# A change to a kernel

A Trainium2 kernel in Tile. Each change is traced through the code before it is run; then its result is given, and at the end why.

## The inputs

From the reference program:

~~~python
D_MODEL = 1024
BATCH = 1
SEQ = 256
DEPTH = 1
CHUNK = 64
D_CONV = D_MODEL
CONV_WIDTH = 31
D_SGU = D_MODEL
SGU_BLOCK = 128
SGU_GROUPS = 8
SGU_GROUP_DIM = D_SGU // SGU_GROUPS
D_IN = 2 * D_CONV + 2 * D_SGU + 2 * D_MODEL
SPLITS = (D_CONV, 2 * D_CONV, 2 * D_CONV + 2 * D_SGU, 2 * D_CONV + 2 * D_SGU + D_MODEL)
N_EXPERTS = 32
TOP_K = 4
D_EXPERT = D_MODEL
SWIGLU_LIMIT = 7.0
SWIGLU_ALPHA = 1.702
MOE_BLOCK = 128
LN_EPS = 1e-5
DEEPNORM_ALPHA = float((2 * DEPTH) ** 0.25)
DEEPNORM_BETA = float((8 * DEPTH) ** -0.25)
RET_WIDTH = D_MODEL
RET_HEADS = 8
RET_HEAD_DIM = RET_WIDTH // RET_HEADS
RET_CHUNK = 128
ROPE_BASE = 10000.0
LRU_WIDTH = D_MODEL
LRU_BLOCKS = 8
LRU_BLOCK_DIM = LRU_WIDTH // LRU_BLOCKS
LRU_C = 8.0
CONV_WIDTH_2 = 4
MIX_WIDTH = RET_WIDTH + LRU_WIDTH
IN_SPLITS = (RET_WIDTH, 2 * RET_WIDTH, 3 * RET_WIDTH, 4 * RET_WIDTH, 4 * RET_WIDTH + LRU_WIDTH)
IN_WIDTH = 4 * RET_WIDTH + 2 * LRU_WIDTH
NORM_EPS = 1e-6
DEPTH_3 = 2
N_MIXERS = 2
def setup_inputs(seed=0):
    out = dict(first_inputs(seed))
    for name, value in second_inputs(seed + 1).items():
        if name != "x":
            out[name + "_2"] = value
    for name, value in third_inputs(seed + 2).items():
        if name != "x":
            out[name + "_3"] = value
    return out
def setup_inputs(seed=0):
    import zlib
    import numpy as np
    out = dict(_drawn_inputs(seed))
    spreads = {}
    factors = {'b_in': 6.262,
     'conv_b': 8.0,
     'ln_a_g': 7.749,
     'ln_a_b': 8.0,
     'b_a': 8.0,
     'ln_v_g': 8.0,
     'ln_v_b': 8.0,
     'b_s': 4.489,
     'b_b': 8.0,
     'b_out': 3.607,
     'b_router': 7.708,
     'b_gu': 5.667,
     'b_dn': 8.0,
     'conv_b_2': 2.85,
     'gate_a_b_2': 33.825,
     'gate_x_b_2': 8.0,
     'gla_norm_3': 5.39,
     'gla_head_gain_3': 37.019,
     's5_norm_3': 48.888,
     's5_lam_re_3': 64.0,
     's5_lam_im_3': 32.232,
     's5_log_dt_3': 32.832,
     's5_b_re_3': 45.808,
     's5_b_im_3': 45.088,
     's5_c_re_3': 44.368,
     's5_c_im_3': 45.592,
     's5_b_glu_3': 59.282,
     'final_norm_3': 30.79}
    for name, (base, spread) in spreads.items():
        noise = np.random.default_rng([zlib.crc32(name.encode()), seed]).standard_normal(out[name].shape)
        drawn = base * np.exp(spread * noise) if base else spread * noise
        out[name] = __import__('jax').numpy.asarray(drawn.astype(out[name].dtype))
    for name, factor in factors.items():
        out[name] = (out[name] * factor).astype(out[name].dtype)
    return out
~~~

## The kernel

This version passes the check below. Parts that the changes do not touch are left out, as marked.

~~~python
import math
from contextlib import ExitStack
import numpy as np
import concourse.bass as bass
import concourse.tile as tile
from concourse import mybir
from concourse.masks import make_identity
F32 = mybir.dt.float32
F32R = mybir.dt.float32r
BF16 = mybir.dt.bfloat16
I32 = mybir.dt.int32
U32 = mybir.dt.uint32
# ... lines 13 to 17 left out
P = 128
T = 256
D = 1024
NE = 32
# ... lines 22 to 28 left out
ORDER += [_q[_c].pop(0) for _c in "ccba" * 5 + "cba" * 2 + "bccc"]
# ... lines 30 to 45 left out
class Stream:
    def __init__(self, K, ctx, name, plan, nw, nh, side, wp=None):
        self.K, self.plan, self.nw, self.ahead = K, plan, nw, nh - 1
        self.wp = wp or ctx.enter_context(K.tc.tile_pool(name=f"wp_{name}", bufs=nw, side=side, reuse_waits="tile"))
        self.hl = ctx.enter_context(K.tc.tile_pool(name=f"hl_{name}", bufs=nh, side=side, reuse_waits="tile"))
        self.tiles, self.used = [], 0
# ... lines 52 to 55 left out
    def extend(self, ctx, n, side):
        pool = ctx.enter_context(self.K.tc.tile_pool(name="wp_more", bufs=n, side=side, reuse_waits="tile"))
        self.more = pool, n, len(self.tiles)
        self.nw += n
    def pool(self):
        if self.more is not None:
# ... lines 62 to 64 left out
        return self.wp
    def load(self, most=1 << 20):
        K, plan = self.K, self.plan
        while len(self.tiles) < min(len(plan), most) and len(self.tiles) < self.used + self.nw:
            ent = plan[len(self.tiles)]
            t = self.pool().tile([P, 4, 512], F32, tag="w", name="wt")
# ... lines 71 to 79 left out
            self.tiles.append(t)
# ... lines 81 to 89 left out
    def split(self, into=None):
# ... lines 91 to 103 left out
        if into is None:
# ... lines 105 to 108 left out
        with K.tc.issue_after(K.hi_after) if K.hi_after is not None else ExitStack():
            nc.scalar.activation(hi, w[:, k0:k0 + 2], AF.Copy)
        e = K.lo_engine()
        with K.tc.issue_after(K.lo_after[e is nc.gpsimd]) if K.lo_after is not None else ExitStack():
            e.tensor_sub(lo, w[:, k0:k0 + 2], hi.bitcast(F32))
        self.parts.append((hi, lo))
# ... lines 115 to 122 left out
    def step(self):
        while len(self.parts) <= self.ahead and self.split():
            pass
        return self.parts.pop(0)
class Kern:
    def __init__(self, tc, I, out):
        self.tc, self.nc, self.I, self.out = tc, tc.nc, I, out
# ... lines 130 to 150 left out
    def background(self, gen, n):
        item = [gen, n, 0]
        self.bg.append(item)
        return item
    def setup(self, ctx):
        tc, nc, I = self.tc, self.nc, self.I
        self.cst = ctx.enter_context(tc.tile_pool(name="cst", bufs=1))
        self.sm = ctx.enter_context(tc.tile_pool(name="sm", bufs=2))
        self.dr = ctx.enter_context(tc.tile_pool(name="dr", bufs=1, space=DRAM))
        self.pd = ctx.enter_context(tc.tile_pool(name="pd", bufs=4, space=PSUM))
        self.px = ctx.enter_context(tc.tile_pool(name="px", bufs=4, space=PSUM))
# ... lines 162 to 174 left out
    def V(self, name, i=None):
        o, n = PV[name]
        if i is None:
            return self.pv[:, o:o + n]
        return self.pv[:, o + i:o + i + 1]
    def act_pool(self, ctx, name, bufs, nb4, side):
        self.ap = ctx.enter_context(self.tc.tile_pool(name=f"ap_{name}", bufs=4, side=side, reuse_waits="tile"))
# ... lines 182 to 185 left out
    def stream(self, ctx, name, plan, nw, nh, side, wp=None):
        self.ws = Stream(self, ctx, name, plan, nw, nh, side, wp)
# ... lines 188 to 235 left out
    def rstd(self, var, eps, scale=None, n=1, r=None):
        nc = self.nc
        if r is None:
# ... lines 239 to 241 left out
        if scale is None:
# ... lines 243 to 245 left out
        if r is None:
# ... lines 247 to 284 left out
    def bcast(self, src_row, n=D, name="bc", tag=None, pool=None, eng=None, bufs=None):
        if pool is None:
# ... lines 287 to 296 left out
    def to_T_part(self, xn, xh, xl, g, ka, kb):
        nc = self.nc
        for k in range(ka, kb, 2):
# ... lines 300 to 303 left out
            for q in range(2):
                kk = k + q
                oh, ol = xh[:, kk], xl[:, kk]
                gg = g(kk) if g is not None else 1.0
                nc.scalar.activation(oh, ps[:, q], AF.Copy, scale=gg)
                if g is None:
                    nc.vector.tensor_sub(ol, ps[:, q], oh.bitcast(F32))
                else:
                    nc.vector.scalar_tensor_tensor(ol, ps[:, q], gg, oh.bitcast(F32), op0=ALU.mult, op1=ALU.subtract)
# ... lines 313 to 316 left out
    def block1(self, ctx):
        nc, I = self.nc, self.I
# ... lines 319 to 329 left out
        for e in dense(wi, 6, 7, 4, 5, 8, 9, 10, 11):
            plan += [e, rest.pop(0)]
        plan += dense(I["w_b"], 0, 1) + dense(I["w_a"], 0, 1) + dense(I["w_out"], 0, 1)
        self.stream(ctx, "block1", plan, 9, 3, "left", self.wp)
# ... lines 334 to 377 left out
        def mod_unit(r, k, w):
# ... lines 379 to 383 left out
            if k == 7:
# ... lines 385 to 387 left out
                m2 = self.modT2.rearrange("p (g q) -> p g q", q=4)
                if r == 1:
                    nc.vector.tensor_copy(m2[:, 0:2], src[:, 2:4])
                else:
                    nc.vector.tensor_scalar(m2[:, 2:4], src[:, 0:2], 1.0, None, op0=ALU.add)
# ... lines 393 to 597 left out
        nc, I, rt = self.nc, self.I, self.rt
# ... lines 599 to 603 left out
        self.w1 = rt.tile([P, 8, NE], F32, name="w1")
# ... lines 605 to 646 left out
        r = self.rstd(mv[:, 1:2], LN_EPS, r=rt.tile([P, 1], F32, name=f"r1{t}"))
        self.s1[t] = mv, r
        if t == 0:
            nc.gpsimd.tensor_mul(nb, nb, r)
            o = x[:, t, hs[1]]
            nc.scalar.activation(o, rr[:, t, hs[1]], AF.Identity, scale=r, bias=nb)
            nc.gpsimd.tensor_mul(o, o, p1g[:, hs[1]])
            nc.gpsimd.tensor_add(o, o, p1b[:, hs[1]])
        for h in vec:
            nc.vector.scalar_tensor_tensor(x[:, t, hs[h]], rr[:, t, hs[h]], mv[:, 0:1], p1g[:, hs[h]],
                                           op0=ALU.subtract, op1=ALU.mult)
        for h in vec:
            nc.vector.scalar_tensor_tensor(x[:, t, hs[h]], x[:, t, hs[h]], r, p1b[:, hs[h]], op0=ALU.mult, op1=ALU.add)
        def stats(t):
            s2 = self.sm.tile([P, 2, 6], F32, tag="bst2", name="bst2")
            for h in range(2):
                nc.vector.bn_stats(s2[:, h], x[:, t, hs[h]])
            mv = rt.tile([P, 2], F32, name=f"mv2{t}")
            self.last_stats = nc.vector.bn_aggr(mv, s2.rearrange("p a b -> p (a b)"))
            self.s2[t] = mv, self.rstd(mv[:, 1:2], LN_EPS, r=rt.tile([P, 1], F32, name=f"r2{t}"))
        if t:
            with self.tc.issue_after(aggr.ins):
                stats(0)
            stats(1)
    def keep_warm(self, n, ins=None):
        with self.tc.issue_after(ins) if ins is not None else ExitStack():
            pw = self.pd.tile([P, P], F32, tag="pd", name="warm")
            for _ in range(n):
                self.nc.tensor.matmul(pw, self.ident, self.ident, start=True, stop=True)
    def logits(self, rrT):
        nc, rt = self.nc, self.rt
        pl = self.px.tile([P, 2, P], F32, tag="px", name="pl")
        for t in range(2):
            for h in range(2):
                for j in range(4):
                    k = 4 * h + j
                    nc.tensor.matmul(pl[32 * j:32 * j + 32, t], self.w1[:, k], rrT[:, k, t * P:(t + 1) * P],
                                     start=h == 0, stop=h == 1)
        part = self.ap.tile([P, 2, P], F32, tag="tv", name="part")
        lg = self.lg = rt.tile([P, 2, NE], F32, name="lg")
        p2 = self.px.tile([P, 2, NE], F32, tag="px", name="pl2")
        for t in range(2):
            nc.scalar.activation(part[:, t], pl[:, t], AF.Copy)
            mm = nc.tensor.matmul(p2[:, t], part[:, t], self.id4, start=True, stop=True)
        self.keep_warm(28, mm.ins)
        tm = rt.tile([P, 2, NE], F32, name="ltm")
        for t in range(2):
            m1, r1 = self.s1[t]
            o = lg[:, t]
            co = rt.tile([P, 1], F32, name=f"co{t}")
            nc.gpsimd.tensor_mul(co, m1[:, 0:1], r1)
            nc.gpsimd.tensor_scalar(tm[:, t], self.rc[:, 0], co, None, op0=ALU.mult)
            nc.gpsimd.tensor_sub(tm[:, t], self.rc[:, 1], tm[:, t])
            nc.scalar.activation(o, p2[:, t], AF.Copy, scale=r1)
            nc.gpsimd.tensor_add(o, o, tm[:, t])
        for t in range(2):
            m2, r2 = self.s2[t]
            o = lg[:, t]
            nc.vector.scalar_tensor_tensor(o, self.rc[:, 2], m2[:, 0:1], o, op0=ALU.mult, op1=ALU.add)
            nc.vector.scalar_tensor_tensor(o, o, r2, self.rc[:, 3], op0=ALU.mult, op1=ALU.add)
    def ln_pair(self, src, st, dst=None):
        nc = self.nc
        dst = src if dst is None else dst
        mv = self.sm.tile([P, 2, 2], F32, tag="bmv2", name="bmv2")
        for t in range(2):
            nc.vector.bn_aggr(mv[:, t], st[t].rearrange("p a b -> p (a b)"))
        r = self.rstd(mv[:, :, 1], LN_EPS, n=2)
        nm = self.sm.tile([P, 1], F32, tag="nmr", name="nmr")
        nc.vector.scalar_tensor_tensor(nm, mv[:, 1, 0:1], -1.0, r[:, 1:2], op0=ALU.mult, op1=ALU.mult)
        nc.scalar.activation(dst[:, 1], src[:, 1], AF.Identity, scale=r[:, 1:2], bias=nm)
        nc.vector.tensor_scalar(dst[:, 0], src[:, 0], mv[:, 0, 0:1], r[:, 0:1], op0=ALU.subtract, op1=ALU.mult)
    def moe(self, ctx):
        tc, nc, I = self.tc, self.nc, self.I
        yp = ctx.enter_context(tc.tile_pool(name="moey", bufs=1, side="right", reuse_waits="tile"))
        y = yp.tile([P, 2, D], F32, name="y")
        bg = y[0:NE].rearrange("p t n -> p (t n)")
        nc.sync.dma_start(bg, I["b_gu"])
        mp = ctx.enter_context(tc.tile_pool(name="moe", bufs=1, side="right", reuse_waits="tile"))
        m2 = ctx.enter_context(tc.tile_pool(name="moe2", bufs=2, side="right", reuse_waits="tile"))
        ml = ctx.enter_context(tc.tile_pool(name="moel", bufs=1, side="left", reuse_waits="tile"))
# ... lines 727 to 743 stand in the diff
            for q in range(parts):
                nc.sync.dma_start(w[:, :, q * m:(q + 1) * m], ap[:, :, q * m:(q + 1) * m])
            return w
        def weights(src, p0=None, p1=None):
            gu, dn = src(I["w_gu"]), src(I["w_dn"])
            return [unit(gu[k:k + 1].rearrange("a p n -> p a n"), 2048, p0) for k in range(8)], \
                lambda: [unit(dn[k], 1024, p1, 2 if p1 and k == 3 else 1) for k in range(4)]
        tg0, dn0 = weights(lambda a: a[0])
        h2 = mp.tile([P, 2, D], F32, name="h2")
        for t in range(2):
            mv, r = self.s2[t]
            nb = self.sm.tile([P, 1], F32, tag="nmr", name="nmr")
            nc.gpsimd.tensor_mul(nb, mv[:, 0:1], r)
            nc.gpsimd.tensor_scalar(nb, nb, -1.0, None, op0=ALU.mult)
            nc.scalar.activation(h2[:, t], x1[:, t], AF.Identity, scale=r, bias=nb)
        def transposed(t):
            o = m2.tile([P, 8, P], F32, tag="xg", name="h2T")
            for k0 in range(0, 8, 4):
                ps = self.px.tile([P, 4, P], F32, tag="px", name="tp")
                for q in range(4):
                    nc.tensor.transpose(ps[:, q], h2[:, t, (k0 + q) * P:(k0 + q + 1) * P], self.ident)
                for q in range(4):
                    modulate(o[:, k0 + q], ps[:, q], k0 + q, k0)
            return o
        def modulate(o, i, k, dve):
            if dve:
                nc.vector.tensor_scalar(o, i, sc2(k), sh2(k), op0=ALU.mult, op1=ALU.add)
            else:
                nc.scalar.activation(o, i, AF.Identity, scale=sc2(k), bias=sh2(k))
        bgu = mp.tile([3 * NE, 2 * E1], BF16, name="bgu")
        iot, icol, tri, keyb, capr, lg = self.iot, self.icol, self.tri, self.keyb, self.capr, self.lg
        ex = mp.tile([P, 2, 4], F32, name="ex")
        nm = mp.tile([P, 2], F32, name="nm")
        sme = mp.tile([P, 2], F32, name="sme")
        for t in range(2):
# ... lines 779 to 790 stand in the diff
        nc.tensor.matmul(pp[:, 1], tri, A[:, 1], start=False, stop=True)
        nc.vector.scalar_tensor_tensor(PW[:, 0], pp, 1.0, A, op0=ALU.add, op1=ALU.mult)
# ... lines 793 to 799 stand in the diff
            n = 4
            for k0 in range(0, 8, n):
                pg = self.px.tile([P, n, M], F32, tag="px", name="pg")
                for k in range(n):
                    for t in range(2):
                        nc.tensor.matmul(pg[:, k], h2[:, t, (k0 + k) * P:(k0 + k + 1) * P], oh[:, t, :M],
                                         start=t == 0, stop=t == 1)
                for k in range(n):
# ... lines 808 to 814 stand in the diff
                                        op0=ALU.is_equal, op1=ALU.mult)
            pt = self.px.tile([P, 2, P], F32, tag="px", name="pcw")
            for t in range(2):
                nc.tensor.transpose(pt[:, t], cw[:, t], self.ident)
            cT = m2.tile([P, 2, P], F32, tag="cT", name="cT")
            nc.scalar.activation(cT, pt, AF.Copy)
            return cT
        def cls(r):
            for r0, r1, cp in CLASSES:
                if r0 <= r < r1:
                    return P // cp
        pc = self.px.tile([NE, NE + 1], F32, tag="px", name="pc")
        for t in range(2):
            nc.tensor.matmul(pc[:, 0:NE], self.ones[:, 0:NE], A[:, t], start=t == 0, stop=t == 1)
        for t in range(2):
            mm = nc.tensor.matmul(pc[:, NE:], A[:, t], self.ones[:, 0:1], start=t == 0, stop=t == 1)
        self.keep_warm(6, mm.ins)
        cnt = mp.tile([NE, NE + 1], F32, name="cnt")
        nc.vector.tensor_copy(cnt, pc)
        key = mp.tile([NE, NE + 1], F32, name="key")
        nc.vector.scalar_tensor_tensor(key, cnt, 64.0, keyb, op0=ALU.mult, op1=ALU.add)
        gt = mp.tile([NE, NE], F32, name="gt")
        rank = mp.tile([NE, 1], F32, name="rank")
        nc.vector.tensor_scalar(gt, key[:, 0:NE], key[:, NE:], None, op0=ALU.is_gt)
        nc.vector.tensor_reduce(rank, gt, axis=AX.X, op=ALU.add)
        R = mp.tile([NE, NE], F32, name="R")
        nc.vector.tensor_scalar(R, iot[:NE, :NE], rank, None, op0=ALU.is_equal)
        R3 = mp.tile([3 * NE, NE], BF16, name="R3")
        for i in range(3):
            nc.gpsimd.tensor_copy(R3[NE * i:NE * i + NE], R)
        pr = self.px.tile([1, 2, NE], F32, tag="px", name="pr")
        nc.tensor.matmul(pr[:, 0], icol[:NE], R, start=True, stop=True)
        nc.tensor.matmul(pr[:, 1], cnt[:, NE:], R, start=True, stop=True)
        ids = mp.tile([1, NE], I32, name="ids")
        got_ids = nc.vector.tensor_copy(ids, pr[:, 0])
        xg = gather(PW[:, 0, :, 0:1], cls(0))
        with tc.issue_after(got_ids.ins):
            nc.vector.tensor_scalar(nm, mx[:, :, 0], -1.0, None, op0=ALU.mult)
            for t in range(2):
                nc.scalar.activation(ex[:, t], mx[:, t, 0:4], AF.Exp, bias=nm[:, t:t + 1], accum_out=sme[:, t:t + 1])
            nc.vector.reciprocal(sme, sme)
            nc.vector.tensor_mul(ex, ex, sme[:, :, None].to_broadcast([P, 2, 4]))
            nc.vector.tensor_mul(oh4, oh4, ex[:, :, :, None].to_broadcast([P, 2, 4, NE]))
            nc.vector.tensor_reduce(PW[:, 1], oh4.rearrange("p t k e -> p t e k"), axis=AX.X, op=ALU.add)
        ovf = mp.tile([1, NE], F32, name="ovf")
        nc.vector.tensor_sub(ovf, pr[:, 1], capr)
        nc.vector.tensor_scalar(ovf, ovf, 0.0, None, op0=ALU.is_gt)
        ovm = mp.tile([1, 1], F32, name="ovm")
        nc.vector.tensor_reduce(ovm, ovf, axis=AX.X, op=ALU.add)
        self.ovi = mp.tile([1, 1], I32, name="ovi")
        nc.vector.tensor_copy(self.ovi, ovm)
        PWT = mp.tile([NE, 2, 2, P], F32, name="PWT")
        pt = self.px.tile([NE, 2, 2, P], F32, tag="px", name="pawt")
        for i in range(2):
            for t in range(2):
                nc.tensor.transpose(pt[:, i, t], PW[:, i, t], self.ident)
        nc.scalar.activation(PWT, pt, AF.Copy)
        ps = self.px.tile([P, 2, 2, NE], F32, tag="px", name="paws")
        for i in range(2):
            for t in range(2):
                nc.tensor.matmul(ps[:, i, t], PWT[:, i, t], R, start=True, stop=True)
        S = mp.tile([P, 2, 2, NE], F32, name="S")
        nc.vector.tensor_copy(S, ps)
        pos, WS = S[:, 0], S[:, 1]
        def bias_down(bdn):
            for t in range(2):
                for n in range(2):
                    pb = self.px.tile([P, 512], F32, tag="px", name="pb")
                    nc.tensor.matmul(pb, PWT[:, 1, t], bdn[:, n * 512:(n + 1) * 512], start=True, stop=True)
                    yo = y[:, t, n * 512:(n + 1) * 512]
                    nc.vector.tensor_add(yo, yo, pb)
        def gate_up(r, J, xg, tg, ahead=None):
            M, Wd = P // J, E1 // J
            npt = max(1, 4 // J)
            ps = [self.pd.tile([P, 512], F32, tag="pd", name="pgu") for _ in range(npt)]
            def cols(w2, j, i):
                if J == 4:
                    return w2.rearrange("p (b n) -> p b n", b=2)[:, :, j * Wd:(j + 1) * Wd]
                h = 2 // J if J < 2 else 1
                half, part = divmod(i, npt // 2)
# ... lines 895 to 914 left out
        def swiglu(J, pairs):
            Wd = E1 // J
            act = m2.tile([P, E1], F32, tag="act", name="act", bufs=2)
            w = Wd // len(pairs)
            for i, (pg, pu) in enumerate(pairs):
                s = slice(i * w, (i + 1) * w)
                g = m2.tile([P, 512], F32, tag="g", name="g", bufs=1)[:, :w]
                sg = m2.tile([P, 512], F32, tag="sg", name="sg", bufs=1)[:, :w]
# ... lines 923 to 929 left out
        def down_product(J, act, td):
            M, Wd = P // J, E1 // J
            nh = Wd // P
            aT = m2.tile([P, 8, P], F32, tag="aT", name="aT", bufs=1)
# ... lines 934 to 949 left out
        def down(r, J, act, td, cT, gain=None, acc=None):
            po, last = down_product(J, act, td)
            ob = m2.tile([P, 2, 512], F32, tag="act", name="ob", bufs=2)
            for n in range(2):
                if gain is None:
                    nc.scalar.activation(ob[:, n], po[n], AF.Copy)
                else:
                    nc.vector.tensor_mul(ob[:, n], po[n], gain[:, n * 512:(n + 1) * 512])
            for n in range(2):
                for t in range(2):
                    pc = acc[t][n] if acc else self.px.tile([P, 512], F32, tag="px", name="pcmb")
                    with tc.issue_after(last.ins):
                        nc.tensor.matmul(pc, cT[:, t], ob[:, n], start=acc is None, stop=True)
                    yo = y[:, t, n * 512:(n + 1) * 512]
                    if acc:
                        with tc.high_priority(offset=400):
                            nc.vector.bn_stats(st[t][:, n], pc)
                    if r == 0 or acc:
                        nc.scalar.activation(yo, pc, AF.Copy)
                    else:
                        nc.vector.tensor_add(yo, yo, pc)
        def inputs(r):
            p_, w_ = pos[:, :, r:r + 1], WS[:, :, r:r + 1]
            return gather(p_, cls(r)), scatter(p_, w_, cls(r))
        st = [self.sm.tile([P, 2, 6], F32, tag="bst", name="bst") for _ in range(2)]
        def stats(t, h):
            nc.vector.bn_stats(st[t][:, h], y[:, t, h * 512:(h + 1) * 512])
        row8 = mp.tile([8, P], F32, name="row8")
        def spread(g2b):
            for n in range(2):
                pb = self.px.tile([P, 512], F32, tag="px", name="pbr")
                for c in range(4):
                    nc.tensor.matmul(pb[:, c * P:(c + 1) * P], self.ident[0:8, 4 * n + c:4 * n + c + 1].to_broadcast([8, P]),
                                     row8, start=True, stop=True)
                nc.scalar.activation(g2b[:, n * 512:(n + 1) * 512], pb, AF.Copy)
        def of_rank(r):
            if r < 2:
                return weights(lambda a: a[r])
            e = nc.sync.value_load(ids[0:1, r:r + 1], min_val=0, max_val=NE - 1)
            return weights(lambda a: a[bass.ds(e, 1)].rearrange("a b p k n -> (a b) p k n" if len(a.shape) == 5
                                                                 else "a b p n -> (a b) p n"),
                           *((self.wp, wp2) if r == ORDER[-1] else ()))
        cT = gq = None
        nx = tg0, dn0
        for i, r in enumerate(ORDER):
            J = cls(r)
            tg, dn = nx
            if i:
                xg, cT = gq
                pairs = gate_up(r, J, xg, tg)
                if i + 1 < NE:
                    gq = inputs(ORDER[i + 1])
            else:
                def ahead(mm):
                    nonlocal cT, gq
                    with tc.issue_after(mm.ins):
                        p1 = m2.tile([P, 2 * E1], BF16, tag="act", name="p1", bufs=2)[:NE]
                        nc.scalar.activation(bgu[:NE], bg, AF.Copy)
                        nc.gpsimd.tensor_sub(bg, bg, bgu[:NE])
                        nc.scalar.activation(p1, bg, AF.Copy)
                        nc.gpsimd.tensor_sub(bg, bg, p1)
                        nc.scalar.activation(bgu[NE:2 * NE], p1, AF.Copy)
                        nc.scalar.activation(bgu[2 * NE:], bg, AF.Copy)
                    cT = scatter(PW[:, 0, :, 0:1], PW[:, 1, :, 0:1], J)
                    gq = inputs(ORDER[1])
                pairs = gate_up(r, J, xg, tg, ahead)
            act = swiglu(J, pairs)
            td = None if i < NE - 2 else dn()
            if i == 9:
                nc.sync.dma_start(row8, self.mod_scr[5].rearrange("(c n) -> c n", n=P))
            if i + 1 < NE:
                nx = of_rank(ORDER[i + 1])
            td = td or dn()
            acc = None
            if i == NE - 1:
                acc = [[self.pd.tile([P, 512], F32, tag="pd", name="pyc") for _ in range(2)] for _ in range(2)]
                for n in range(2):
                    for t in range(2):
                        nc.tensor.matmul(acc[t][n], self.ident, y[:, t, n * 512:(n + 1) * 512], start=True, stop=False)
            down(r, J, act, td, cT, g2b if i > NE - 3 else None, acc)
            if i == 9:
                bdn = slot(1024)[:NE, 0]
                nc.sync.dma_start(bdn, I["b_dn"])
                bias_down(bdn)
            if i == NE - 3:
                g2b = slot(1024, wp2)[:, 0]
                spread(g2b)
                for t in range(2):
                    nc.gpsimd.tensor_mul(y[:, t], y[:, t], g2b)
# ... lines 1039 to 1048 stand in the diff
            for t in range(2):
                nc.tensor.transpose(pt[:, t], ov[:, t], self.ident)
            nc.tensor.transpose(pt[:, 2, 0:NE], R, self.ident[:NE, :NE])
            ovT = m2.tile([NE, 3, P], F32, tag="act", name="ovT", bufs=2)
            nc.vector.tensor_copy(ovT[:, 0:2], pt[:, 0:2])
            nc.vector.tensor_copy(ovT[:, 2, 0:NE], pt[:, 2, 0:NE])
            pw = self.px.tile([NE, 2, P], F32, tag="px", name="pwo")
            nc.tensor.matmul(pw, ovT[:, 2, 0:NE], ovT[:, 0:2], start=True, stop=True)
            wo = m2.tile([NE, 2, P], F32, tag="cT", name="wo")
            nc.vector.tensor_copy(wo, pw)
            wscr = self.dr.tile([NE, 2, P], F32, name="wscr")
            nc.sync.dma_start(wscr, wo)
            seq = m2.tile([1, NE], F32, tag="sg", name="seq", bufs=1)
            nc.vector.memset(seq, 1.0)
            nc.vector.tensor_tensor_scan(seq, seq, ovf, 0.0, op0=ALU.mult, op1=ALU.add)
            hit = m2.tile([1, NE, NE], F32, tag="act", name="hit", bufs=2)
            nc.vector.tensor_scalar(seq, seq, -1.0, None, op0=ALU.add)
            nc.vector.tensor_tensor(hit, iot[0:1, 0:NE, None].to_broadcast([1, NE, NE]),
                                    seq[:, None, :].to_broadcast([1, NE, NE]), op=ALU.is_equal)
            idf = m2.tile([1, NE], F32, tag="g", name="idf", bufs=1)
            nc.vector.tensor_copy(idf, ids)
            nc.vector.tensor_mul(idf, idf, ovf)
            nc.vector.tensor_mul(hit, hit, idf[:, None, :].to_broadcast([1, NE, NE]))
            nc.vector.tensor_reduce(seq, hit, axis=AX.X, op=ALU.add)
            lsi = m2.tile([1, NE], I32, tag="g", name="lsi", bufs=1)
            nc.vector.tensor_copy(lsi, seq)
            lscr = self.dr.tile([NE, 1], I32, name="lscr")
            nc.sync.dma_start(lscr.rearrange("e o -> o e"), lsi)
            with tc.For_i(0, over, 1) as j:
                eid = self.sm.tile([1, 1], I32, tag="eid", name="eid")
                nc.sync.dma_start(eid, lscr[bass.ds(j, 1)])
                e = nc.sync.value_load(eid[0:1, 0:1], min_val=0, max_val=NE - 1)
                dyn = lambda a, pat: a[bass.ds(e, 1)].rearrange(pat)
                wcol = self.sm.tile([P, 2], F32, tag="wcol", name="wcol")
                nc.sync.dma_start(wcol, dyn(wscr, "o t p -> p (o t)"))
                be = m2.tile([33, E1], F32, tag="xg", name="be")
                for i in range(2):
                    nc.sync.dma_start(be[32 * i:32 * i + 1], I["b_gu"][bass.ds(e, 1), i * E1:(i + 1) * E1])
                for t in range(2):
                    hT = transposed(t)
                    ps = [self.pd.tile([P, 512], F32, tag="pd", name="pgu") for _ in range(4)]
                    for i in range(4):
                        q = 32 * (i // 2)
                        nc.tensor.matmul(ps[i], self.ones[q:q + 1, :], be[q:q + 1, i % 2 * 512:(i % 2 + 1) * 512],
                                         start=True, stop=False)
                    for k in range(8):
                        w = unit(dyn(I["w_gu"], "o b p n -> (o b) p n")[k:k + 1].rearrange("a p n -> p a n"), 2048, wp2)
                        for i in range(4):
                            nc.tensor.matmul(ps[i], hT[:, k], w[:, 0, i * 512:(i + 1) * 512],
                                             start=False, stop=k == 7)
                    td = [unit(dyn(I["w_dn"], "o b p k n -> (o b) p k n")[k], 1024, wp2) for k in range(4)]
                    act = swiglu(1, [(ps[0], ps[2]), (ps[1], ps[3])])
                    po, _ = down_product(1, act, td)
                    for n in range(2):
                        yo = y[:, t, n * 512:(n + 1) * 512]
                        ob = m2.tile([P, 512], F32, tag="g", name="ob", bufs=1)
                        nc.vector.scalar_tensor_tensor(ob, po[n], wcol[:, t:t + 1], g2b[:, n * 512:(n + 1) * 512],
                                                       op0=ALU.mult, op1=ALU.mult)
                        nc.vector.tensor_add(yo, yo, ob)
            for t in range(2):
                for h in range(2):
                    stats(t, h)
        self.keep_warm(4)
        mv = self.sm.tile([P, 2, 2], F32, tag="bmv2", name="bmv2")
        with tc.high_priority(offset=400):
            for t in range(2):
                nc.vector.bn_aggr(mv[:, t], st[t].rearrange("p a b -> p (a b)"))
            r = self.rstd(mv[:, :, 1], LN_EPS, n=2)
            nm = self.sm.tile([P, 1], F32, tag="nmr", name="nmr")
            nc.vector.scalar_tensor_tensor(nm, mv[:, 1, 0:1], -1.0, r[:, 1:2], op0=ALU.mult, op1=ALU.mult)
            for h in range(2):
                s_ = slice(h * 512, (h + 1) * 512)
                self.normed = nc.vector.tensor_scalar(x1[:, 0, s_], y[:, 0, s_], mv[:, 0, 0:1], r[:, 0:1],
                                                      op0=ALU.subtract, op1=ALU.mult).ins
                self.normed_act = nc.scalar.activation(x1[:, 1, s_], y[:, 1, s_], AF.Identity, scale=r[:, 1:2], bias=nm).ins
    def split_T(self, src, oh, ol, lo_eng=None):
        nc = self.nc
        nc.scalar.activation(oh, src, AF.Copy)
        (lo_eng or nc.vector).tensor_sub(ol, src, oh.bitcast(F32))
    def plan_block2(self):
# ... lines 1129 to 1134 left out
    def block2(self, ctx):
        tc, nc, I = self.tc, self.nc, self.I
# ... lines 1137 to 1206 left out
        if self.s5_pool is not None:
# ... lines 1208 to 1262 left out
        for nm in ("qT", "kT"):
# ... lines 1264 to 1274 left out
            qk.append(dst)
# ... lines 1276 to 1359 left out
    def gla(self, ctx):
        tc, nc, I = self.tc, self.nc, self.I
# ... lines 1362 to 1454 left out
        def head(h):
            vh = v[h // 2][:, :, h % 2 * 512:(h % 2 + 1) * 512]
            S = None
            for t in range(2):
                Sn = []
                for half in range(2):
                    n = 2 * t + half
                    Sn.append(S)
# ... lines 1463 to 1468 left out
                    if So is None:
# ... lines 1470 to 1475 left out
                for half in range(2):
                    if Sn[half] is not None:
# ... lines 1478 to 1487 left out
        for n in range(4):
# ... lines 1489 to 1496 left out
            if n % 2:
# ... lines 1498 to 1500 left out
                ys.append((yh, yl, 0))
# ... lines 1502 to 1518 left out
    def to_T2(self, z, xh, xl, g):
        nc = self.nc
        for k in range(0, 8, 2):
# ... lines 1522 to 1525 left out
            for q in range(2):
                kk = k + q
                pi = ps[:, q].rearrange("p (n j) -> p n j", j=8)
                oh = xh[:, kk].rearrange("p (j n) -> p n j", j=8)
                ol = xl[:, kk].rearrange("p (j n) -> p n j", j=8)
                nc.scalar.activation(oh, pi, AF.Copy, scale=g(kk))
                nc.vector.scalar_tensor_tensor(ol, pi, g(kk), oh.bitcast(F32), op0=ALU.mult, op1=ALU.subtract)
            yield
    def s5_setup(self):
        tc, nc, I = self.tc, self.nc, self.I
# ... lines 1536 to 1610 left out
    def s5_steps(self):
        tc, nc, I = self.tc, self.nc, self.I
# ... lines 1613 to 1617 left out
        def step(i):
# ... lines 1619 to 1652 left out
            done.append((i, bl, cm))
# ... lines 1654 to 1679 left out
        for i in range(16):
            for n_, _ in enumerate(step(i)):
                yield
                if n_ == 3 and i:
                    yield from products(*done.pop(0))
        yield
        yield from products(*done.pop(0))
    def plan_s5(self):
        I = self.I
# ... lines 1689 to 1696 left out
    def s5(self, ctx):
        tc, nc, I = self.tc, self.nc, self.I
# ... lines 1699 to 1899 left out
def tile512(w):
    K, N = w.shape
# ... lines 1902 to 1976 left out
def build(tc, I, out):
    with ExitStack() as ctx:
        K = Kern(tc, I, out)
        K.setup(ctx)
        with ExitStack() as c2:
            K.wp = c2.enter_context(tc.tile_pool(name="wp", bufs=9, side="left", reuse_waits="tile"))
            K.rt = c2.enter_context(tc.tile_pool(name="rt", bufs=1, side="left"))
# ... lines 1984 to 1988 left out
        K.dg = ctx.enter_context(tc.tile_pool(name="dg", bufs=1, side="left"))
        K.hxp = ctx.enter_context(tc.tile_pool(name="hxp", bufs=1, side="right", reuse_waits="tile"))
        with ExitStack() as c2:
            K.stream(c2, "block2", K.plan_block2() + K.plan_gla(), 4, 3, "left")
            with ExitStack() as c3:
                K.s5_pool = c3.enter_context(tc.tile_pool(name="s5p", bufs=1, side="left", reuse_waits="tile"))
# ... lines 1995 to 2001 left out
            K.ws.extend(c2, 5, "left")
# ... lines 2003 to 2009 left out
    I = {n[3:]: nc.dram_tensor(n, a.shape, mybir.dt.from_np(a.dtype), kind="ExternalInput").ap()
         for n, a in arrays.items()}
# ... lines 2012 to 2016 left out
~~~

## The check

Each version is built for the chip and then run in the instruction-level simulator with its race detector on. The run must end, and the outputs must be finite and agree with the reference within bounds. A version can fail by a data race, a semaphore race, a deadlock, NaN or inf, wrong values, a read of memory that it has not written, or a refusal by the build. The simulator fills memory that was never written with NaN and refuses most reads of bytes that still belong to an earlier tile. Tile gives a tile its slot at its first write; tiles of one tag take their slots in the order in which the code first writes them, while other ready work may be reordered; a deadlock over slots is found when the kernel is built.

## Change 1, to the kernel above

~~~diff
--- before.py
+++ after.py
@@ -727,17 +727,24 @@
         mx = ml.tile([P, 2, 8], F32, name="mx")
         ix = ml.tile([P, 2, 8], U32, name="ix")
         ixf = ml.tile([P, 2, 4], F32, name="ixf")
-        wp2 = ctx.enter_context(tc.tile_pool(name="wp2", bufs=7, side="left", reuse_waits="tile"))
-        count = [0]
+        wp2 = ctx.enter_context(tc.tile_pool(name="wp2", bufs=1, side="left", reuse_waits="tile"))
+        for i in range(8):
+            wp2.tile([P, 2048], F32, tag=f"w{i}", name="wt")
+        MORE, FREED = (8, 10, 11, 12, 13, 14, 15, 16), (4, 7, 2, 1, 0, 5, 3, 6)
+        count = [0, 0]
         x1 = self.xres
         E1 = 1024
         sh2 = lambda k: self.modT2[:, k:k + 1]
         sc2 = lambda k: self.modT2[:, 8 + k:9 + k]
         def slot(n, pool=None):
             if pool is None:
-                pool = self.wp if count[0] % 16 < 9 else wp2
+                pool = wp2 if count[0] % 17 in MORE else self.wp
                 count[0] += 1
-            return pool.tile([P, 2048], F32, tag="w", name="wt").rearrange("p (k n) -> p k n", n=n)
+            tag = "w"
+            if pool is wp2:
+                tag = f"w{FREED[count[1] % 8]}"
+                count[1] += 1
+            return pool.tile([P, 2048], F32, tag=tag, name="wt").rearrange("p (k n) -> p k n", n=n)
         def unit(ap, n, pool=None, parts=1):
             w = slot(n, pool)
             m = n // parts
@@ -779,12 +786,12 @@
             nc.vector.max(mx[:, t], lg[:, t])
             nc.vector.max_index(ix[:, t], mx[:, t], lg[:, t])
         nc.vector.tensor_copy(ixf, ix[:, :, 0:4])
-        oh4 = mp.tile([P, 2, 4, NE], F32, name="oh4")
+        oh4 = m2.tile([P, 2, 4, NE], F32, tag="cT", name="oh4")
         nc.vector.tensor_tensor(oh4, iot[:, None, None, 0:NE].to_broadcast([P, 2, 4, NE]),
                                 ixf[:, :, :, None].to_broadcast([P, 2, 4, NE]), op=ALU.is_equal)
         A = mp.tile([P, 2, NE], F32, name="A")
         nc.vector.tensor_reduce(A, oh4.rearrange("p t k e -> p t e k"), axis=AX.X, op=ALU.add)
-        PW = mp.tile([P, 2, 2, NE], F32, name="PW")
+        PW = m2.tile([P, 2, 2, NE], F32, tag="act", name="PW", bufs=2)
         pp = self.px.tile([P, 2, NE], F32, tag="px", name="ppos")
         nc.tensor.matmul(pp[:, 0], tri, A[:, 0], start=True, stop=True)
         nc.tensor.matmul(pp[:, 1], self.ones, A[:, 0], start=True, stop=False)
@@ -793,7 +800,7 @@
         nc.vector.tensor_scalar(PW[:, 0], PW[:, 0], -1.0, None, op0=ALU.add)
         def gather(pos, J):
             M = P // J
-            oh = m2.tile([P, 2, P], F32, tag="oh", name="oh")
+            oh = m2.tile([P, 2, P], F32, tag="oh", name="oh", bufs=1)
             for t in range(2):
                 nc.vector.tensor_scalar(oh[:, t, :M], iot[:, :M], pos[:, t], None, op0=ALU.is_equal)
             xg = m2.tile([P, 8, P], F32, tag="xg", name="xg")
@@ -808,7 +815,7 @@
                     modulate(xg[:, k0 + k, :M], pg[:, k], k0 + k, k0)
             return xg
         def scatter(pos, ws, J):
-            cw = m2.tile([P, 2, P], F32, tag="cw", name="cw")
+            cw = m2.tile([P, 2, P], F32, tag="cw", name="cw", bufs=1)
             for t in range(2):
                 nc.vector.tensor_scalar(cw[:, t].rearrange("p (j m) -> p j m", j=J),
                                         iot[:, None, :P // J].to_broadcast([P, J, P // J]), pos[:, t], ws[:, t],
@@ -1039,10 +1046,10 @@
                     nc.vector.scalar_tensor_tensor(y[:, t], x1[:, t], ALPHA, y[:, t], op0=ALU.mult, op1=ALU.add)
         over = nc.values_load(self.ovi[0:1, 0:1], min_val=0, max_val=NE)
         with tc.If(over > 0):
-            capb = m2.tile([P, NE], F32, tag="oh", name="capb")
+            capb = m2.tile([P, NE], F32, tag="oh", name="capb", bufs=1)
             for r0, r1, cp in CLASSES:
                 nc.gpsimd.memset(capb[:, r0:r1], float(cp))
-            ov = m2.tile([P, 2, NE], F32, tag="cw", name="ov")
+            ov = m2.tile([P, 2, NE], F32, tag="cw", name="ov", bufs=1)
             nc.vector.tensor_tensor(ov, pos, capb[:, None, :].to_broadcast([P, 2, NE]), op=ALU.is_ge)
             nc.vector.tensor_mul(ov, ov, WS)
             pt = self.px.tile([NE, 3, P], F32, tag="px", name="pov")
~~~

### Trace

1. The hunks, in order.
 - Hunk 1: `wp2` goes from one tag "w" with 7 slots to eight tags w0..w7 of one slot each (`bufs=1`), 8192 bytes per partition per slot. Eight tiles are made that nothing writes. `slot` picks the pool by `count[0] % 17 in MORE`, and the tag by `FREED[count[1] % 8]`.
 - Hunk 2: `oh4` moves from `mp` to `m2` tag "cT" (2 slots). `PW` moves to `m2` tag "act" (2 slots).
 - Hunk 3: tag "oh" goes to one slot.
 - Hunk 4: tag "cw" goes to one slot.
 - Hunk 5: `capb` and `ov` get `bufs=1`, matching those tags.

2. Space. `wp2` grows from 57344 to 65536 bytes, +8192. Hunks 2 to 4 take away 1024 (`oh4`), 512 (`PW`), 1024 (`oh`) and 1024 (`cw`), 3584 in all, so the net growth is 4608 bytes per partition. The contents of `cst`, `rt` and several other pools are among the lines left out, so the total cannot be formed. A refusal for space stays a small open possibility.

3. The eight unwritten tiles. Does each hold its slot from the `wp2.tile(...)` call? A tile gets its slot at its first write, and these have none, nor any reader. They fix the order of the tags and occupy nothing.

4. `oh4` in "cT". Its size is 2·4·32·4 = 1024 bytes, the same as `cT` (2·128·4). It is written first and takes one slot. Its last accessor is `nc.vector.tensor_reduce(PW[:, 1], oh4...)`, before the main loop. In `ahead`, `scatter` for rank 0 takes the other slot, and `inputs(ORDER[1])` takes the slot of `oh4` once that reduce is done. The reduce needs neither `cT`, so no cycle arises here.

5. `PW` in "act". It is 512 bytes in a slot of 4096. Writers: the `PW[:, 0]` ops and the reduce into `PW[:, 1]`. Readers: the first `gather`, the transposes into `pawt`, and `scatter(PW[:, 0, :, 0:1], PW[:, 1, :, 0:1], J)` in `ahead`. First writes in the tag: `PW`, `p1`, then `act` of `swiglu(0)`, then `ob`. Does `p1`, written before that scatter, displace `PW`? No: `p1` takes the second slot. `act` is the third and waits for `PW` or `p1`, whichever is released first; neither the scatter's reads nor the readers of `p1` need `act`. The call to `ahead` lies in the part of `gate_up` left out, but `gate_up` returns `pairs` before `swiglu` runs.

6. "oh" and "cw" with one slot. `gather` writes `oh`, its matmuls read it, and nothing later in the program reads it. The next `gather` waits for those matmuls. `scatter` does the same with `cw` and its two transposes. `capb` and `ov` come after the last of them. These only lose overlap.

7. `wp2` in the plain stream. `MORE` has eight residues of 17, leaving nine for `self.wp`, which has nine slots. Each tag holds one tile and is reused after eight further `wp2` requests. An ordinary weight tile is consumed soon after its load. Is any tile of `wp2` longer lived? Yes: `g2b = slot(1024, wp2)[:, 0]`, made at `i == NE - 3` = 29 and read in `down(r, J, act, td, cT, g2b if i > NE - 3 else None, acc)` for i = 30 and 31, and again inside the `If`.

8. Counting `count[0]`. First trip: `tg0` takes 0..7; at i=0 `of_rank(ORDER[1])` takes 8..15 and `dn0` takes 16..19. Each of i = 0..29 adds 8 for the next gate tiles and 4 for its own down tiles; `bdn` at i = 9 adds one. After i = 29 the count is 8 + 30·12 + 1 = 369. `g2b` raises only `count[1]`; call its value there c, so `g2b` has tag FREED[c % 8].

9. i = 30. `td = None if i < NE - 2 else dn()` runs `dn()` at once: counts 369..372, mod 17 = 12, 13, 14, 15, all in `MORE`. These four use c+1..c+4. Then `of_rank(ORDER[31])` passes `self.wp, wp2`, so the eight gate tiles go to `wp` explicitly and leave `count[1]` alone.

10. i = 31. `dn()` requests four units from `wp2`: c+5, c+6, c+7, c+8. The last, k = 3, has (c+8) % 8 = c % 8, which is the tag of `g2b`. That tag has one slot. Its load, the `nc.sync.dma_start(w[:, :, ...])` in `unit` (two parts for k = 3), is the tile's first write and needs `g2b` released.

11. Can `g2b` be released first? Its readers include `nc.vector.tensor_mul(ob[:, n], po[n], gain[:, ...])` in `down(31)`. There `po` comes from `down_product(J, act, td)`, to which all four `td` tiles are passed. The body of `down_product` is left out, so its use of `td[3]` is not printed, though the four tiles make up the whole `w_dn` matrix. If it uses it: the load waits for `g2b`'s last read, that read waits for `po`, and `po` waits for the load.

12. The `If` reads `g2b` too, in `nc.vector.scalar_tensor_tensor(ob, po[n], wcol[:, t:t + 1], g2b[...])`. Before it in t = 0, `unit(..., 2048, wp2)` runs for k = 0..7: eight consecutive requests cover all eight tags, the tag of `g2b` included. Printed matmuls `nc.tensor.matmul(ps[i], hT[:, k], w[...])` consume each, and `act`, `po` and the read of `g2b` follow from `ps`. So one load would need a slot whose holder is read again downstream of that load. The body is scheduled whether or not `over` is zero.

13. Does the old form close this? There, one tag had seven interchangeable slots: with `g2b` holding one, six others served the later loads. With one slot per tag no alternative remains, and `slot` skips no tag for a live tile.

14. Weighing. Hunks 2 to 5 close. The certain fault is the slot cycle on the tag of `g2b`, first at the fourth down tile of the last expert and again in the overflow loop; no schedule avoids it, since each time a later read of `g2b` needs `po`, and `po` needs the new tile. A space refusal would come earlier but nothing printed shows one. The forecast is a deadlock over slots, reported when the kernel is built.

Verdict before the run: it deadlocks (chance of passing: 4 in 100).

### Result

The version deadlocked.

~~~text
DeadlockException: Deadlock detected!
Tile wt_8260 (needed by I-8261, InstDMACopy from kernel.py::752) is waiting for a slot of tag 'w1' of pool 'wp2' (bufs=1); all of that tag's slots are held by wt_8038.
Tile wt_8794 (needed by I-8795, InstDMACopy from kernel.py::79) is waiting for a slot of tag 'w' of pool 'wp_block2' (bufs=4); all of that tag's slots are held by wt_8705, wt_8707, wt_8711, wt_8713.
If the tiles on a line above must be live at the same time, raise bufs= for their tag or give some of them another tag.
  line 2020, in kernel: with tile.TileContext(nc, schedule_with_timeline_sim=True) as tc:
~~~

## Trying a fix

Steps 10 to 12 found it: c is 171, so `g2b`, likely wt_8038, holds w1; wt_8260 is the fourth down tile, index 179. The wp_block2 line is likely downstream. Rotation must skip the held tag, which also cures the overflow loop without more space.

~~~diff
--- before.py
+++ after.py
@@ -732,5 +732,5 @@
             wp2.tile([P, 2048], F32, tag=f"w{i}", name="wt")
         MORE, FREED = (8, 10, 11, 12, 13, 14, 15, 16), (4, 7, 2, 1, 0, 5, 3, 6)
-        count = [0, 0]
+        count = [0, 0, None]
         x1 = self.xres
         E1 = 1024
@@ -743,4 +743,6 @@
             tag = "w"
             if pool is wp2:
+                if count[1] % 8 == count[2]:
+                    count[1] += 1
                 tag = f"w{FREED[count[1] % 8]}"
                 count[1] += 1
@@ -1041,4 +1043,5 @@
             if i == NE - 3:
                 g2b = slot(1024, wp2)[:, 0]
+                count[2] = (count[1] - 1) % 8
                 spread(g2b)
                 for t in range(2):
~~~

After `g2b` takes w1, seven tags rotate. The fourth down tile of i = 31 then takes w0, last held by the first down tile of i = 30, whose use does not need it. In the overflow loop each load waits for a tile seven requests earlier, already consumed in code order. No bytes are added. A space refusal or another slot cycle that the first hid remains possible, but less likely than a pass. Chance of passing: 86 in 100.

The patched version passed the check.

The pass confirms that the slot cycle is gone and that the wait in `wp_block2` went with it. The patch cures the fault: the eight tags stay, and after `g2b` seven turn over, which gives up w1 for later loads. "Rotation must skip the held tag" is too strong, as a slot of its own for `g2b`, given the space, would also do. No hunk was tested alone, and the patched version was not run on a chip.

## Why change 1 failed

The rule that decides the case comes from the code and the message: with `bufs=1` a tag has one slot, so its next tile waits for the last use of the one before, even while other tags of the pool are free. Before the change, one tag with seven slots let any released slot serve the next load, so the long-lived `g2b` cost one slot and blocked no request.

On a chip. The build stops while the instructions are being ordered, so no program exists and nothing reaches a chip.

The trace in hindsight. Steps 8 to 11 decided it, and their counts recount: 369, the residues 12 to 15, and the eighth later request meeting the tag of `g2b`. The trace left c symbolic. Step 11 rested on the left-out body of `down_product`, and said so; step 12 gave a path to the same kind of cycle, in the overflow loop, of which the loads, the matmuls into `ps` and the read of `g2b` are printed. The message names one such tile of `wp2`, likely the one of step 10, so no run showed the loop's cycle by itself. The patched version has neither, since the rotation skips the tag. Step 2's open doubt about space is settled: the patched version keeps the same pools and builds. The pass agrees with steps 4 to 6 but tests none of their hunks alone.

To carry over. When a pool with several interchangeable slots becomes a rotation of one-slot tags, look for a tile that outlives a full round and count the requests after it. Outside an `If`, loop or critical section that writes the next one, reuse of its tag is only a wait if the tile's last use does not depend, directly, through other waits or through an order that the instructions must keep (first writes within a tag, `issue_after`, a manual schedule, a barrier), on the next tile of that tag. If it does depend on it, keep the tag out of the rotation while the tile lives, or give the tile a slot of its own.
